# MLP activation transpose moved from the PE array and PSUM to VectorE 32x32 block transposes in SBUF, with new semaphores and a later ln_b load

A Trainium2 kernel in raw Bass, reviewed for correctness before it was run.

## The reference

~~~python
import math
import jax, jax.numpy as jnp
from jax import lax
import numpy as np
D_MODEL = 2048
BATCH = 1
SEQ = 256
DEPTH = 2
CHUNK = 64
N_MIXERS = 2
N_ATTN_LAYERS = (DEPTH + 1) // 2
N_SGU_LAYERS = DEPTH // 2
HEAD_DIM = 64
N_HEADS = D_MODEL // HEAD_DIM
N_KV_HEADS = 4
GROUP = N_HEADS // N_KV_HEADS
Q_WIDTH = N_HEADS * HEAD_DIM
KV_WIDTH = N_KV_HEADS * HEAD_DIM
QKV_WIDTH = Q_WIDTH + 2 * KV_WIDTH
WINDOW = 128
WINDOW_CHUNKS = WINDOW // CHUNK
BAND = WINDOW_CHUNKS * CHUNK
ROT_DIM = HEAD_DIM // 4
ROPE_THETA = 500000.0
NEG_INF = -1e30
SGU_BLOCK = 128
SGU_WIDTH = D_MODEL
SGU_GROUPS = 8
SGU_GROUP_DIM = SGU_WIDTH // SGU_GROUPS
D_FF = 4 * D_MODEL
NORM_EPS = 1e-6
POS_OFFSET_MAX = 65536
kernel_name = "hybrid_swa_sink_gmlp_trunk"
def rms_norm(x, g):
    xf = x.astype(jnp.float32)
    y = xf * lax.rsqrt(jnp.mean(xf * xf, axis=-1, keepdims=True) + NORM_EPS)
    return (y * g.astype(jnp.float32)).astype(x.dtype)
def partial_rotary(t, cos, sin):
    half = ROT_DIM // 2
    tr = t[..., :ROT_DIM].astype(jnp.float32)
    t1, t2 = tr[..., :half], tr[..., half:]
    rot = jnp.concatenate([t1 * cos - t2 * sin, t2 * cos + t1 * sin], axis=-1)
    return jnp.concatenate([rot.astype(t.dtype), t[..., ROT_DIM:]], axis=-1)
def chunk_band(t):
    parts = []
    for s in range(WINDOW_CHUNKS - 1, -1, -1):
        if s == 0:
            parts.append(t)
        else:
            pad = [(0, 0), (s, 0)] + [(0, 0)] * (t.ndim - 2)
            parts.append(jnp.pad(t[:, :-s], pad))
    return jnp.concatenate(parts, axis=2)
def sliding_window_sink_attention(h, positions, w_qkv, w_o, sinks):
    B, S, _ = h.shape
    n_chunks = S // CHUNK
    qkv = h @ w_qkv
    q = qkv[..., :Q_WIDTH].reshape(B, S, N_HEADS, HEAD_DIM)
    k = qkv[..., Q_WIDTH:Q_WIDTH + KV_WIDTH].reshape(B, S, N_KV_HEADS, HEAD_DIM)
    v = qkv[..., Q_WIDTH + KV_WIDTH:].reshape(B, S, N_KV_HEADS, HEAD_DIM)
    inv_freq = ROPE_THETA ** (-jnp.arange(0, ROT_DIM, 2, dtype=jnp.float32) / ROT_DIM)
    ang = positions.astype(jnp.float32)[..., None] * inv_freq
    cos = jnp.cos(ang)[:, :, None, :]
    sin = jnp.sin(ang)[:, :, None, :]
    q = partial_rotary(q, cos, sin)
    k = partial_rotary(k, cos, sin)
    q = q.reshape(B, n_chunks, CHUNK, N_KV_HEADS, GROUP, HEAD_DIM).astype(jnp.float32)
    kb = chunk_band(k.reshape(B, n_chunks, CHUNK, N_KV_HEADS, HEAD_DIM)).astype(jnp.float32)
    vb = chunk_band(v.reshape(B, n_chunks, CHUNK, N_KV_HEADS, HEAD_DIM)).astype(jnp.float32)
    shift_j = (WINDOW_CHUNKS - 1) - jnp.arange(BAND) // CHUNK
    valid = jnp.arange(n_chunks)[:, None] >= shift_j[None, :]
    scale = 1.0 / math.sqrt(HEAD_DIM)
    scores = jnp.einsum('bcqkgd,bcjkd->bckgqj', q, kb) * scale
    scores = jnp.where(valid[None, :, None, None, None, :], scores, NEG_INF)
    sink = sinks.astype(jnp.float32).reshape(1, 1, N_KV_HEADS, GROUP, 1, 1)
    m = jnp.maximum(jnp.max(scores, axis=-1, keepdims=True), sink)
    p = jnp.exp(scores - m)
    probs = p / (jnp.sum(p, axis=-1, keepdims=True) + jnp.exp(sink - m))
    o = jnp.einsum('bckgqj,bcjkd->bcqkgd', probs, vb)
    o = o.reshape(B, S, Q_WIDTH).astype(h.dtype)
    return o @ w_o
def chunked_spatial_gating(h, w_in, ln_g, ln_b, w_s, b_s):
    B, S, _ = h.shape
    z = jax.nn.gelu(h @ w_in)
    u, v = z[..., :SGU_WIDTH], z[..., SGU_WIDTH:]
    vf = v.astype(jnp.float32)
    mu = jnp.mean(vf, axis=-1, keepdims=True)
    var = jnp.mean(jnp.square(vf - mu), axis=-1, keepdims=True)
    vn = (vf - mu) * lax.rsqrt(var + NORM_EPS) * ln_g.astype(jnp.float32) + ln_b.astype(jnp.float32)
    vn = vn.reshape(B, S // SGU_BLOCK, SGU_BLOCK, SGU_GROUPS, SGU_GROUP_DIM)
    cidx = jnp.arange(SGU_BLOCK) // CHUNK
    mask = cidx[None, :] <= cidx[:, None]
    ws = jnp.where(mask[None], w_s.astype(jnp.float32), 0.0)
    sv = jnp.einsum('gij,bnjgc->bnigc', ws, vn) + b_s.astype(jnp.float32).T[:, :, None]
    gated = u.astype(jnp.float32) * sv.reshape(B, S, SGU_WIDTH)
    return gated.astype(h.dtype) @ w_out_placeholder_guard(w_s, gated) if False else None
def w_out_placeholder_guard(a, b):
    return a
def sgu_mixer(h, w_in, ln_g, ln_b, w_s, b_s, w_out):
    B, S, _ = h.shape
    z = jax.nn.gelu(h @ w_in)
    u, v = z[..., :SGU_WIDTH], z[..., SGU_WIDTH:]
    vf = v.astype(jnp.float32)
    mu = jnp.mean(vf, axis=-1, keepdims=True)
    var = jnp.mean(jnp.square(vf - mu), axis=-1, keepdims=True)
    vn = (vf - mu) * lax.rsqrt(var + NORM_EPS) * ln_g.astype(jnp.float32) + ln_b.astype(jnp.float32)
    vn = vn.reshape(B, S // SGU_BLOCK, SGU_BLOCK, SGU_GROUPS, SGU_GROUP_DIM)
    cidx = jnp.arange(SGU_BLOCK) // CHUNK
    mask = cidx[None, :] <= cidx[:, None]
    ws = jnp.where(mask[None], w_s.astype(jnp.float32), 0.0)
    sv = jnp.einsum('gij,bnjgc->bnigc', ws, vn) + b_s.astype(jnp.float32).T[:, :, None]
    gated = u.astype(jnp.float32) * sv.reshape(B, S, SGU_WIDTH)
    return gated.astype(h.dtype) @ w_out
def squared_relu_mlp(h, w_up, w_down):
    return jnp.square(jax.nn.relu(h @ w_up)) @ w_down
def setup_inputs(seed: int = 0) -> dict:
    key = jax.random.key(seed)
    ks = jax.random.split(key, 16)
    f32 = jnp.float32
    x = jax.random.normal(ks[0], (BATCH, SEQ, D_MODEL), f32)
    offsets = jax.random.randint(ks[1], (BATCH, 1), 0, POS_OFFSET_MAX, dtype=jnp.int32)
    positions = offsets + jnp.arange(SEQ, dtype=jnp.int32)[None, :]
    norm_gains = 1.0 + 0.05 * jax.random.normal(ks[2], (DEPTH, 4, D_MODEL), f32)
    attn_w_qkv = jax.random.normal(ks[3], (N_ATTN_LAYERS, D_MODEL, QKV_WIDTH), f32) * D_MODEL ** -0.5
    attn_w_o = jax.random.normal(ks[4], (N_ATTN_LAYERS, Q_WIDTH, D_MODEL), f32) * Q_WIDTH ** -0.5
    attn_sinks = jax.random.normal(ks[5], (N_ATTN_LAYERS, N_HEADS), f32)
    sgu_w_in = jax.random.normal(ks[6], (N_SGU_LAYERS, D_MODEL, 2 * SGU_WIDTH), f32) * D_MODEL ** -0.5
    sgu_ln_g = 1.0 + 0.05 * jax.random.normal(ks[7], (N_SGU_LAYERS, SGU_WIDTH), f32)
    sgu_ln_b = 0.02 * jax.random.normal(ks[8], (N_SGU_LAYERS, SGU_WIDTH), f32)
    sgu_w_s = jax.random.normal(ks[9], (N_SGU_LAYERS, SGU_GROUPS, SGU_BLOCK, SGU_BLOCK), f32) * SGU_BLOCK ** -0.5
    sgu_b_s = 0.1 * jax.random.normal(ks[10], (N_SGU_LAYERS, SGU_GROUPS, SGU_BLOCK), f32)
    sgu_w_out = jax.random.normal(ks[11], (N_SGU_LAYERS, SGU_WIDTH, D_MODEL), f32) * SGU_WIDTH ** -0.5
    mlp_w_up = jax.random.normal(ks[12], (DEPTH, D_MODEL, D_FF), f32) * D_MODEL ** -0.5
    mlp_w_down = jax.random.normal(ks[13], (DEPTH, D_FF, D_MODEL), f32) * D_FF ** -0.5
    return {"x": x, "positions": positions, "norm_gains": norm_gains,
            "attn_w_qkv": attn_w_qkv, "attn_w_o": attn_w_o, "attn_sinks": attn_sinks,
            "sgu_w_in": sgu_w_in, "sgu_ln_g": sgu_ln_g, "sgu_ln_b": sgu_ln_b,
            "sgu_w_s": sgu_w_s, "sgu_b_s": sgu_b_s, "sgu_w_out": sgu_w_out,
            "mlp_w_up": mlp_w_up, "mlp_w_down": mlp_w_down}
def reference(x, positions, norm_gains, attn_w_qkv, attn_w_o, attn_sinks,
              sgu_w_in, sgu_ln_g, sgu_ln_b, sgu_w_s, sgu_b_s, sgu_w_out,
              mlp_w_up, mlp_w_down):
    h = x
    for i in range(DEPTH):
        g = norm_gains[i]
        j = i // N_MIXERS
        a = rms_norm(h, g[0])
        if i % N_MIXERS == 0:
            a = sliding_window_sink_attention(a, positions, attn_w_qkv[j], attn_w_o[j], attn_sinks[j])
        else:
            a = sgu_mixer(a, sgu_w_in[j], sgu_ln_g[j], sgu_ln_b[j], sgu_w_s[j], sgu_b_s[j], sgu_w_out[j])
        h = h + rms_norm(a, g[1])
        c = squared_relu_mlp(rms_norm(h, g[2]), mlp_w_up[i], mlp_w_down[i])
        h = h + rms_norm(c, g[3])
    return h
_drawn_inputs = setup_inputs
def setup_inputs(seed=0):
    import zlib
    import numpy as np
    out = dict(_drawn_inputs(seed))
    spreads = {}
    factors = {'attn_sinks': 6.809, 'sgu_ln_b': 5.769}
    for name, (base, spread) in spreads.items():
        noise = np.random.default_rng([zlib.crc32(name.encode()), seed]).standard_normal(out[name].shape)
        drawn = base * np.exp(spread * noise) if base else spread * noise
        out[name] = __import__('jax').numpy.asarray(drawn.astype(out[name].dtype))
    for name, factor in factors.items():
        out[name] = (out[name] * factor).astype(out[name].dtype)
    return out
~~~

## The kernel before

This version passed the check below.

Parts that the change does not touch are left out, as marked.

~~~python
import math
from contextlib import ExitStack, contextmanager
import numpy as np
import concourse.bass as bass
from concourse import mybir
F32 = mybir.dt.float32
F32R = mybir.dt.float32r
I32 = mybir.dt.int32
ALU = mybir.AluOpType
ACT = mybir.ActivationFunctionType
AX_X = mybir.AxisListType.X
P = 128
SEQ = 256
TOK = SEQ // P
D = 2048
KB = D // P
COL = 512
NB = D // COL
SLAB_KB = 2
SLAB = SLAB_KB * COL
RAW_SLOTS = 4
SLOTS = 8
LEAD = 3
PAIRS = KB // SLAB_KB // 2
QUARTERS = 4
HEADS, HD, KVH = 32, 64, 4
GROUP = HEADS // KVH
PAIRED = GROUP // 2
CHUNK = 64
ROT = HD // 4
HALF = ROT // 2
THETA = 500000.0
SG = 8
SGD = D // SG
EPS = 1e-6
SCALE = 1.0 / math.sqrt(HD)
UNIT = [(0, 0), (1, 0), (2, 0), (0, 1), (1, 1), (2, 1), (3, 0), (3, 1)]
UNITS = len(UNIT)
B_KV, B_Q, B_WO = 0, 1, 5
B_MLP0 = B_WO + NB
B_V = B_MLP0 + 2 * NB * QUARTERS
B_U, B_OUT = B_V + NB, B_V + 2 * NB
B_MLP1 = B_V + 3 * NB
BLOCKS = B_MLP1 + 2 * NB * QUARTERS
T_MLP0 = 2 * UNITS
T_V = T_MLP0 + 2 * NB * QUARTERS
T_U = T_V + UNITS
T_MLP1 = T_U + 2 * NB + UNITS
TWO_PI = 2 * math.pi
PI_1 = 6.28125
PI_2 = float(np.float32(math.floor((TWO_PI - PI_1) * 2.0 ** 19) / 2.0 ** 19))
PI_3 = float(np.float32(TWO_PI - PI_1 - PI_2))
ROUNDER = 1.5 * 2.0 ** 23
PI_MAX = float(np.nextafter(np.float32(math.pi), np.float32(0)))
class Chain:
    def __init__(self, eng, sem):
        self.eng, self.sem, self.n = eng, sem, 0
    def link(self, ins):
        self.n = self.n + 1
        ins.then_inc(self.sem, 1)
        self.eng.wait_ge(self.sem, self.n)
# ... lines 62 to 68 left out
def trunk(nc, x, positions, gains, w_qkv, w_o, sinks, w_in, ln_g, ln_b, w_s, b_s, w_out, w_up, w_down, out):
    ctx = ExitStack()
    with ctx:
        def sb(name, shape, dt=F32):
            return ctx.enter_context(nc.sbuf_tensor(name, shape, dt))
        def bank(name):
            return ctx.enter_context(nc.psum_tensor(name, [P, COL], F32))
        def sem(name):
            return ctx.enter_context(nc.semaphore(name))
# ... lines 78 to 117 left out
        p_sum = sb("p_sum", [P, 2, PAIRED])
        den = sb("den", [P, 2, PAIRED])
        r_den = sb("r_den", [P, 2, PAIRED])
        stats = sb("stats", [P, TOK, NB, 6])
        moments = sb("moments", [P, TOK, 2])
        yf = y[:, :, :].rearrange("p t n -> p (t n)")
        k_sb = yf[:, 0:1024].rearrange("p (t n) -> p t n", t=TOK)
        kT = yf[:, 1024:2048].rearrange("p (g n) -> p g n", g=KVH)
        qT = yf[:, 2048:3072].rearrange("p (c h n) -> p c h n", c=4, h=PAIRED)
        k_cur = yf[:, 3072:3072 + SEQ]
        probs = [buf[:, 0:1024].rearrange("p (b n) -> p b n", b=2) for buf in (work, gain)]
        pT = work[:, 1024:2048].rearrange("p (b n) -> p b n", b=2)
        v_band = work[:, 2048:2816].rearrange("p (v n) -> p v n", v=3)
        v_cur = work[:, 2816:3008].rearrange("p (v n) -> p v n", v=3)
        ws_raw = s[:, :, :].rearrange("p t (g n) -> p (t g) n", n=P)
        lnb = work[:, 0:D]
        wsT = work[:, D:D + SG * P].rearrange("p (g n) -> p g n", g=SG)
        acc = [bank("acc0"), bank("acc1")]
        tb = [bank("t0"), bank("t1")]
        scores = ctx.enter_context(nc.psum_tensor("scores", [P, 2, COL], F32))
        sc = [scores[:, 0, :], scores[:, 1, :]]
        ob = [bank("o0"), bank("o1")]
        junk = ob[1]
        x_landed = [sem(f"x_landed{i}") for i in range(UNITS)]
        gains_landed = sem("gains_landed")
        pos_landed = sem("pos_landed")
        sinks_landed = sem("sinks_landed")
        ws_landed = sem("ws_landed")
        row_landed = [sem(f"row_landed{i}") for i in range(6)]
        slab_landed = [sem(f"slab_landed{i}") for i in range(RAW_SLOTS)]
        out_stored = sem("out_stored")
        consts_made = sem("consts_made")
        zeros_made = sem("zeros_made")
        pos_cast = sem("pos_cast")
        pos_filled = sem("pos_filled")
        hi_made = sem("hi_made")
        lo_made = sem("lo_made")
        slab_used = sem("slab_used")
        half_done = sem("half_done")
        acc_free = sem("acc_free")
        t_filled = sem("t_filled")
        t_hi = sem("t_hi")
        t_lo = sem("t_lo")
        h_ready = sem("h_ready")
        squared = sem("squared")
        y_squared = sem("y_squared")
        y_scaled = sem("y_scaled")
        norm_sum = sem("norm_sum")
        norm_mean = sem("norm_mean")
        norm_root = sem("norm_root")
        norm_done = sem("norm_done")
        small_filled = sem("small_filled")
        small_copied = sem("small_copied")
        angles_made = sem("angles_made")
        sincos_made = sem("sincos_made")
        qkv_evac = sem("qkv_evac")
        rotated = sem("rotated")
        kt_filled = sem("kt_filled")
        kt_copied = sem("kt_copied")
        qt_filled = sem("qt_filled")
        qt_copied_act = sem("qt_copied_act")
# ... lines 179 to 190 left out
        normed = sem("normed")
        gates_made = sem("gates_made")
        gates_ready = sem("gates_ready")
        gated = sem("gated")
        out_ready = sem("out_ready")
        dve_chain = sem("dve_chain")
        block = ctx.enter_context(nc.Block())
        def at_least(eng, sem_, value):
            if not isinstance(value, int) or value > 0:
                eng.wait_ge(sem_, value)
        def product_done(eng, blk, t):
            if t == 0:
                eng.wait_ge(half_done, blk + 1)
            else:
                eng.wait_ge(slab_used, (blk + 1) * (2 * PAIRS))
        def keys(c):
            return (CHUNK, 0) if c == 0 else (2 * CHUNK, (c - 1) * CHUNK)
        def slab_ahead(blk, i):
            i = i + 2 * LEAD
            return (blk, i) if i < 2 * PAIRS else (blk + 1, i - 2 * PAIRS)
        @block.sync
        def _(sp):
            def load_x(n):
                pair, t = UNIT[n]
                f = slice(pair * COL, (pair + 1) * COL)
                sp.dma_start(h[:, t, f], x[0].rearrange("(t p) n -> p t n", p=P)[:, t, f]).then_inc(x_landed[n], 16)
            def load_block(blk, w, col, kb0=0, slabs=range(2 * PAIRS)):
                rows = w.rearrange("(k p) n -> p k n", p=P)
                for i in slabs:
                    at_least(sp, lo_made, blk * (2 * PAIRS) + (i + 1 - RAW_SLOTS))
                    src = rows[:, bass.ds(kb0 + i * SLAB_KB, SLAB_KB), bass.ds(col, COL)]
                    sp.dma_start(w_raw[:, i % RAW_SLOTS, :].rearrange("p (k n) -> p k n", k=SLAB_KB), src
                                 ).then_inc(slab_landed[i % RAW_SLOTS], 16)
            def load_mlp(base, layer):
                for q0, q1 in ((0, 1), (1, QUARTERS)):
                    with sp.Fori(q0, q1) as q:
                        with sp.Fori(0, NB) as j:
# ... lines 228 to 246 left out
            for n in range(UNITS):
                t, c = n // NB, n % NB
                f = slice(c * COL, (c + 1) * COL)
                sp.wait_ge(out_ready, n + 1)
                sp.dma_start(out[0, t * P:(t + 1) * P, f], h[:, t, f]).then_inc(out_stored, 16)
            sp.wait_ge(out_stored, 16 * UNITS)
        @block.gpsimd
        def _(pool):
            nc.gpsimd.memset(ident[:, :], 0.0).then_inc(consts_made, 1)
            pool.wait_ge(consts_made, 1)
            nc.gpsimd.affine_select(out=ident[:, :], in_=ident[:, :], compare_op=ALU.not_equal, fill=1.0,
                                    base=0, pattern=[[-1, P]], channel_multiplier=1).then_inc(consts_made, 1)
            for i in range(HALF):
                f = float(np.float32(THETA) ** np.float32(-2.0 * i / ROT))
                nc.gpsimd.memset(freq[:, i:i + 1], f).then_inc(consts_made, 1)
            def load_row(n, dst, row):
                pool.dma_start(dst, row.partition_broadcast(P)).then_inc(row_landed[n], 16)
            pool.wait_ge(pt_filled, 2 * KVH)
            load_row(0, gain[:, :], gains[0, 1])
            pool.dma_start(bs_rows[:, :], b_s[0]).then_inc(ws_landed, 16)
            pool.wait_ge(y_scaled, 2 * NB)
            load_row(1, gain[:, :], gains[0, 3])
            load_row(3, lnb, ln_b[0])
            nc.gpsimd.memset(wsT[CHUNK:P, :, 0:CHUNK], 0.0).then_inc(ws_masked, 1)
            pool.wait_ge(y_scaled, 4 * NB)
            pool.wait_ge(h_ready, 2 * UNITS)
            load_row(2, gain[:, :], ln_g[0])
            pool.dma_start(ws_raw, w_s[0].rearrange("g i j -> i g j")).then_inc(ws_landed, 16)
            pool.wait_ge(normed, 2 * NB)
            load_row(4, gain[:, :], gains[1, 1])
            pool.wait_ge(y_scaled, 6 * NB)
            load_row(5, gain[:, :], gains[1, 3])
        @block.tensor
        def _(pe):
            def multiply_slab(blk, x_hi, x_lo, i, t, bank=acc):
                if i == 0 and not (isinstance(blk, int) and blk <= B_Q):
                    pe.wait_ge(acc_free, blk * 2 + (t - 1))
                if t == 0:
                    pe.wait_ge(lo_made, blk * (2 * PAIRS) + (i + 1))
                for k in range(SLAB_KB):
                    kb = i * SLAB_KB + k
                    tok = slice(t * P, (t + 1) * P)
                    col = slice(k * COL, (k + 1) * COL)
                    w1, w2 = w_hi[:, i % SLOTS, col], w_lo[:, i % SLOTS, col]
                    nc.tensor.matmul(bank[t][:, :], lhsT=x_hi[:, kb, tok], rhs=w1, start=(kb == 0), stop=False)
# ... lines 292 to 296 left out
                elif i == 2 * PAIRS - 1:
                    last.then_inc(half_done, 1)
            def multiply(blk, x_hi, x_lo, pair, t, between=None):
                multiply_slab(blk, x_hi, x_lo, 2 * pair, t)
                if between:
                    between()
                multiply_slab(blk, x_hi, x_lo, 2 * pair + 1, t)
            def transpose_s(t, use, ready, count):
                pe.wait_ge(ready, count)
                at_least(pe, t_lo, (use - 1) * 4)
# ... lines 307 to 309 left out
            def transpose_unit(n, use0, first_layer=False):
# ... lines 311 to 319 left out
                last.then_inc(t_filled, 1)
            def last_block(blk, use0=None):
                for pair in (0, 1):
                    for t in range(TOK):
# ... lines 324 to 335 left out
            def first_block(blk, use0, first_layer=False):
# ... lines 337 to 345 left out
                for step, (t, i) in enumerate(order):
                    pe.wait_ge(t_lo, (use0 + UNIT.index((i // 2, t))) * 4 + (i % 2 + 1) * SLAB_KB)
                    multiply_slab(blk, a_hi, a_lo, i, t, sc if first_layer else acc)
                    if step in units:
                        transpose_unit(units[step], use0, first_layer)
                h_base[0] += 0 if first_layer else UNITS
            h_base = [0]
            def plain_block(blk, x_hi, x_lo, hooks=None, between=None):
                for pair in range(PAIRS):
                    for half in range(TOK):
# ... lines 356 to 399 left out
            def attend(blk, g, x_hi, x_lo, in_o=False):
                transpose_q(g, 0)
                steps = {
                    (0, 0): [lambda: transpose_q(g, 1), lambda: score(g, 0)],
                    (1, 0): [lambda: score(g, 1)],
                    (1, 1): [lambda: transpose_p(g, 0)],
                    (2, 0): [lambda: weigh_v(g, 0)],
                    (2, 1): [lambda: transpose_p(g, 1)],
                    (3, 0): [lambda: weigh_v(g, 1)],
                }
                between = {}
                if in_o:
                    steps[2, 1] += [lambda: pe.wait_ge(o_lo, 2 * KVH - 1)]
                    between[3, 0] = lambda: weigh_v(g, 1)
                    steps[3, 0] = [lambda: pe.wait_ge(o_lo, 2 * KVH)]
                plain_block(blk, x_hi, x_lo, steps, between)
            def mlp(base, layer, use0, then):
                def up_to_b(q, j, t):
                    use = q * (2 * NB) + j * 2 + (use0 + UNITS + t)
                    transpose_s(t, use, squared, q * (2 * NB) + j * 2 + (2 * NB * QUARTERS * layer + t + 1))
                def both(q, j):
                    return {(0, 0): [lambda: up_to_b(q, j, 0)], (0, 1): [lambda: up_to_b(q, j, 1)]}
                def quarter(q, blk, first, then=None, last=False):
                    if first:
                        first_block(blk, use0)
                    else:
                        plain_block(blk, a_hi, a_lo)
                    with pe.Fori(1, NB) as j:
                        plain_block(blk + j, a_hi, a_lo, both(q, j - 1))
                    down(q, blk + NB, 0, both(q, NB - 1))
                    with pe.Fori(1, NB - 1 if last else NB) as j:
                        down(q, blk + (NB + j), j, None)
                    if last:
                        last_block(blk + 2 * NB - 1, then)
                def down(q, blk, j, hooks):
                    for pair in range(PAIRS):
                        if hooks and pair == PAIRS - 1:
                            pe.wait_ge(t_lo, q * (8 * NB) + 4 * (use0 + UNITS + 2 * NB))
                        for half in range(TOK):
                            multiply(blk, b_hi, b_lo, pair, half)
                            for step in (hooks or {}).get((pair, half), ()):
                                step()
                quarter(0, base, True)
                with pe.Fori(1, QUARTERS - 1) as q:
                    quarter(q, q * (2 * NB) + base, False)
                quarter(QUARTERS - 1, base + (QUARTERS - 1) * 2 * NB, False, then, True)
            pe.wait_ge(zeros_made, 1)
            idle_products(5)
            pe.wait_ge(consts_made, 2)
            pe.wait_ge(gains_landed, 16)
            nc.tensor.transpose(ob[0][:, 0:P], gain_rows[:, :], ident[:, :]).then_inc(small_filled, 1)
            first_block(B_KV, 0, first_layer=True)
            def transpose_k(t):
                pe.wait_ge(rotated, 1)
                for g in range(KVH):
                    last = nc.tensor.transpose(tb[t][:, g * P:(g + 1) * P], k_sb[:, t, g * P:(g + 1) * P],
                                               ident[:, :])
                last.then_inc(kt_filled, 1)
            plain_block(B_Q, a_hi, a_lo, {(1, 0): [lambda: transpose_k(0)], (1, 1): [lambda: transpose_k(1)]})
            pe.wait_ge(kt_copied, 2)
            with pe.Fori(0, KVH - 1) as g:
                attend(g + (B_Q + 1), g, a_hi, a_lo)
            pe.wait_ge(o_lo, 2 * (KVH - 1))
            attend(B_WO, KVH - 1, b_hi, b_lo, in_o=True)
# ... lines 464 to 498 left out
            def gated_ready():
                pe.wait_ge(t_lo, 4 * (T_U + 2 * NB))
            plain_block(B_OUT, b_hi, b_lo, {(0, 0): [lambda: u_to_b(NB - 1, 0)],
                                            (0, 1): [lambda: u_to_b(NB - 1, 1)],
# ... lines 503 to 508 left out
        def _(act):
            def split_slab(blk, i):
                act.wait_ge(slab_landed[i % RAW_SLOTS],
                            blk * (32 * PAIRS // RAW_SLOTS) + 16 * (i // RAW_SLOTS + 1))
                at_least(act, slab_used, blk * (2 * PAIRS) + (i + 1 - SLOTS))
                nc.scalar.activation(w_hi[:, i % SLOTS, :], w_raw[:, i % RAW_SLOTS, :], ACT.Copy).then_inc(hi_made, 1)
            def split_slabs(blk, pair):
                for i in (2 * pair, 2 * pair + 1):
                    split_slab(blk, i)
            def split_next(blk, *slabs):
                for i in slabs:
                    if not (isinstance(blk, int) and blk == BLOCKS - 1 and i + 2 * LEAD >= 2 * PAIRS):
# ... lines 521 to 523 left out
            def split_unit(n, use0, norm):
# ... lines 525 to 530 left out
                last.then_inc(t_hi, 1)
            def split_s(t, use, kb0):
                act.wait_ge(t_filled, use + 1)
                nc.scalar.activation(b_hi[:, bass.ds(kb0, 4), t * P:(t + 1) * P],
                                     tb[t][:, :].rearrange("p (k n) -> p k n", k=4), ACT.Copy).then_inc(t_hi, 1)
            def take_root(tok=slice(0, TOK)):
                norms[0] += 1
                act.wait_ge(norm_mean, norms[0])
                nc.scalar.activation(root[:, tok], mean_sq[:, tok], ACT.Sqrt).then_inc(norm_root, 1)
            norms = [0]
            def square_h(t, part):
                f = slice(part * D // 2, (part + 1) * D // 2)
                nc.scalar.activation(b_hi[:, 8 * part + 4 * t:8 * part + 4 * t + 4, :].rearrange("p k n -> p (k n)"),
                                     h[:, t, f], ACT.Square, accum_out=pre_ssq[:, part, t:t + 1]).then_inc(norm_sum, 1)
            def first_block(blk, use0, norm, evac, layer0=False):
                h0 = h_seen[0]
                h_seen[0] += 0 if layer0 else UNITS
                def square(t, part):
                    if layer0:
                        for pair in (2 * part, 2 * part + 1):
                            act.wait_ge(x_landed[UNIT.index((pair, t))], 16)
                    else:
                        act.wait_ge(h_ready, h0 + UNIT.index((2 * part + 1, t)) + 1)
                    square_h(t, part)
                if layer0:
# ... lines 556 to 588 left out
            h_seen = [0]
            def read_out(blk, t, dst, func):
                product_done(act, blk, t)
                return nc.scalar.activation(dst, acc[t][:, :], func, scale=r_in[:, t:t + 1])
            def square_y(blk, j, t, n):
                act.wait_ge(acc_free, blk * 2 + (t + 1))
                at_least(act, y_squared, j * TOK + (n + t))
                nc.scalar.activation(junk[:, :], y[:, t, bass.ds(j * COL, COL)], ACT.Square,
                                     accum_out=ssq[:, t, bass.ds(j, 1)]).then_inc(y_squared, 1)
            def product_to_y(base, j, n=None):
                for pair in range(PAIRS):
                    split_ahead(base + j, pair)
                if n is not None:
                    for t in range(TOK):
                        square_y(base + j, j, t, n)
            def last_block(blk, n, then=None):
                for pair in range(PAIRS - 1):
                    split_ahead(blk, pair)
                square_y(blk, NB - 1, 0, n)
                take_root(slice(0, 1))
                if then:
                    split_unit(0, *then)
                    split_unit(1, *then)
                square_y(blk, NB - 1, 1, n)
                take_root(slice(1, 2))
            def mlp(base, layer, use0, n, then):
                def up_tile(blk, t):
                    read_out(blk, t, s[:, t, :], ACT.Relu).then_inc(acc_free, 1)
                    act.wait_ge(acc_free, blk * 2 + (t + 1))
                    nc.scalar.activation(s[:, t, :], s[:, t, :], ACT.Square).then_inc(squared, 1)
                def up_evac(blk):
                    for t in range(TOK):
                        up_tile(blk, t)
                def up_splits(q, j):
                    for t in range(TOK):
                        split_s(t, q * (2 * NB) + j * 2 + (use0 + UNITS + t), j * 4)
                def quarter(q, blk, first, last):
                    if first:
                        first_block(blk, use0, 4 * layer + 2, lambda t: up_tile(blk, t))
                    else:
                        for pair in range(PAIRS):
                            split_ahead(blk, pair)
                        up_evac(blk)
                    with act.Fori(1, NB) as j:
                        split_ahead(blk + j, 0)
                        up_splits(q, j - 1)
                        for pair in range(1, PAIRS):
                            split_ahead(blk + j, pair)
                        up_evac(blk + j)
                    split_ahead(blk + NB, 0)
                    up_splits(q, NB - 1)
                    for pair in range(1, PAIRS):
                        split_ahead(blk + NB, pair)
                    if last:
                        for t in range(TOK):
                            square_y(blk + NB, 0, t, n)
                    if last:
                        with act.Fori(1, NB - 1) as j:
                            product_to_y(blk + NB, j, n)
                        last_block(blk + 2 * NB - 1, n, then)
                    else:
                        with act.Fori(1, NB) as j:
                            product_to_y(blk + NB, j)
                quarter(0, base, True, False)
                with act.Fori(1, QUARTERS - 1) as q:
                    quarter(q, q * (2 * NB) + base, False, False)
                quarter(QUARTERS - 1, base + (QUARTERS - 1) * 2 * NB, False, True)
            act.dma_start(gain_rows[:, :], gains.rearrange("l i (k p) -> (l i k) p", p=P)).then_inc(gains_landed, 16)
            act.dma_start(pos_i[:, :], positions[0].rearrange("(t p) -> t p", p=P)).then_inc(pos_landed, 16)
            act.wait_ge(consts_made, 2)
            nc.scalar.activation(warm[:, :], ident[:, 0:1], ACT.Sqrt)
            act.wait_ge(small_filled, 1)
            nc.scalar.activation(gain_cols[:, :], ob[0][:, 0:P], ACT.Copy).then_inc(small_copied, 1)
            act.wait_ge(small_copied, 1)
            def kv_evac(t):
# ... lines 664 to 673 left out
            def q_evac(blk, t):
                read_out(blk, t, s[:, t, :], ACT.Copy).then_inc(acc_free, 1)
            split_ahead(B_Q, 0)
            split_ahead(B_Q, 1)
# ... lines 678 to 741 left out
            def v_tile(j, t):
                read_out(j + B_V, t, y[:, t, bass.ds(j * COL, COL)], ACT.Gelu_apprx_tanh).then_inc(acc_free, 1)
            def v_evac(j):
                for t in range(TOK):
# ... lines 746 to 757 left out
            for i in range(2):
                full = sc[i][:, :].rearrange("p (g n) -> p g n", g=4)
                nc.scalar.activation(wsT[0:CHUNK, 4 * i:4 * i + 4, :], full[0:CHUNK], ACT.Copy)
                nc.scalar.activation(wsT[CHUNK:P, 4 * i:4 * i + 4, CHUNK:P], full[CHUNK:P, :, CHUNK:P],
                                     ACT.Copy).then_inc(small_copied, 1)
            act.wait_ge(small_filled, 3)
            nc.scalar.activation(bs_cols[:, :], ob[0][:, 0:SG], ACT.Copy).then_inc(small_copied, 1)
            for pair in range(1, PAIRS):
                split_ahead(B_U, pair)
# ... lines 767 to 787 left out
        def _(dve):
# ... lines 789 to 791 left out
            def split_slab(blk, i):
                dve.wait_ge(hi_made, blk * (2 * PAIRS) + (i + 1))
                nc.vector.tensor_tensor(w_lo[:, i % SLOTS, :], w_raw[:, i % RAW_SLOTS, :],
                                        w_hi[:, i % SLOTS, :].bitcast(F32), ALU.subtract).then_inc(lo_made, 1)
            def split_slabs(blk, pair):
                for i in (2 * pair, 2 * pair + 1):
                    split_slab(blk, i)
            def split_next(blk, *slabs):
                for i in slabs:
                    if not (isinstance(blk, int) and blk == BLOCKS - 1 and i + 2 * LEAD >= 2 * PAIRS):
                        split_slab(*slab_ahead(blk, i))
            def split_ahead(blk, pair):
                split_next(blk, 2 * pair, 2 * pair + 1)
            def split_unit(n, use0, norm):
                pair, t = UNIT[n]
                dve.wait_ge(t_hi, use0 + n + 1)
                for k in range(4):
                    kb = 4 * pair + k
                    tok = slice(t * P, (t + 1) * P)
                    nc.vector.scalar_tensor_tensor(
                        out=a_lo[:, kb, tok], in0=tb[n % 2][:, k * P:(k + 1) * P],
                        scalar=gain_cols[:, norm * KB + kb:norm * KB + kb + 1],
                        in1=a_hi[:, kb, tok].bitcast(F32), op0=ALU.mult, op1=ALU.subtract).then_inc(t_lo, 1)
            def split_s(t, use, kb0):
                dve.wait_ge(t_hi, use + 1)
                at = (slice(None), bass.ds(kb0, 4), slice(t * P, (t + 1) * P))
                nc.vector.tensor_tensor(b_lo[at], tb[t][:, :].rearrange("p (k n) -> p k n", k=4),
                                        b_hi[at].bitcast(F32), ALU.subtract).then_inc(t_lo, 4)
            def update_h(n, done=h_ready):
                pair, t = UNIT[n]
                f = slice(pair * COL, (pair + 1) * COL)
                last = pair == NB - 1
                nc.vector.scalar_tensor_tensor(out=h[:, t, f], in0=s[:, t, :] if last else y[:, t, f],
                                               scalar=r_out[:, t:t + 1],
                                               in1=h[:, t, f], op0=ALU.mult, op1=ALU.add).then_inc(done, 1)
            def mean(tok=slice(0, TOK)):
                norms[0] += 1
                nc.vector.tensor_scalar(mean_sq[:, tok], sum_sq[:, tok], 1.0 / D, EPS, ALU.mult, ALU.add
                                        ).then_inc(norm_mean, 1)
            def inverse(dst, tok=slice(0, TOK)):
                dve.wait_ge(norm_root, norms[0])
                nc.vector.reciprocal(dst[:, tok], root[:, tok]).then_inc(norm_done, 1)
            def first_block(blk, use0, norm, layer0=False):
                def update(n):
# ... lines 836 to 873 left out
            def tile_to_y(blk, j, add, t):
                dst = y[:, t, bass.ds(j * COL, COL)]
                product_done(dve, blk, t)
                if add:
                    nc.vector.tensor_tensor(dst, acc[t][:, :], dst, ALU.add).then_inc(acc_free, 1)
                else:
                    nc.vector.tensor_copy(dst, acc[t][:, :]).then_inc(acc_free, 1)
            def to_y(blk, j, add):
                for t in range(TOK):
                    tile_to_y(blk, j, add, t)
            def scale_y(j, t, n):
                dst = y[:, t, bass.ds(j * COL, COL)]
                dve.wait_ge(y_squared, j * TOK + (n + t + 1))
                nc.vector.tensor_tensor(dst, dst, gain[:, bass.ds(j * COL, COL)], ALU.mult).then_inc(y_scaled, 1)
            def scale_to_s(blk, t):
                dve.wait_ge(acc_free, 2 * blk + t + 1)
                nc.vector.tensor_tensor(s[:, t, :], y[:, t, D - COL:D], gain[:, D - COL:D], ALU.mult
                                        ).then_inc(y_scaled, 1)
            def product_to_y(blk0, j, add, n=None):
                for pair in range(PAIRS):
                    split_ahead(blk0 + j, pair)
                to_y(blk0 + j, j, add)
                if n is not None:
                    for t in range(TOK):
                        scale_y(j, t, n)
            def finish_y(blk0, add, n, then=None):
                with dve.Fori(1, NB - 1) as j:
                    product_to_y(blk0, j, add, n)
# ... lines 902 to 904 left out
                for t in range(TOK):
# ... lines 906 to 908 left out
                    tile_to_y(blk, NB - 1, add, t)
                    if not (t == 1 and then):
                        scale_to_s(blk, t)
                    else:
                        split_unit(1, *then)
                    dve.wait_ge(y_squared, n + 2 * (NB - 1) + t + 1)
                    link(nc.vector.tensor_reduce(sum_sq[:, tok], ssq[:, t, :], AX_X, ALU.add))
                    mean(tok)
                    if t == 1 and then:
                        scale_to_s(blk, t)
                    inverse(r_out, tok)
                    dve.wait_ge(norm_done, norms[0])
                    dve.wait_ge(y_scaled, n + 2 * (NB - 1) + t + 1)
                    for unit in range(3 * t, 3 * t + (3 if t == 0 or not then else 1)):
                        update_h(unit, h_ready if then else out_ready)
                    if not then:
                        update_h(UNIT.index((NB - 1, t)), out_ready)
            def mlp(base, layer, use0, n, then):
                def up_splits(q, j):
                    for t in range(TOK):
                        split_s(t, q * (2 * NB) + j * 2 + (use0 + UNITS + t), j * 4)
                def quarter(q, blk, first, last):
                    if first:
                        first_block(blk, use0, 4 * layer + 2)
                    else:
                        for pair in range(PAIRS):
                            split_ahead(blk, pair)
                    with dve.Fori(1, NB) as j:
                        split_ahead(blk + j, 0)
                        up_splits(q, j - 1)
                        for pair in range(1, PAIRS):
                            split_ahead(blk + j, pair)
                    split_ahead(blk + NB, 0)
                    up_splits(q, NB - 1)
                    for pair in range(1, PAIRS):
                        split_ahead(blk + NB, pair)
                    to_y(blk + NB, 0, not first)
                    if last:
                        for t in range(TOK):
                            scale_y(0, t, n)
                        finish_y(blk + NB, True, n, then)
                    else:
                        with dve.Fori(1, NB) as j:
                            product_to_y(blk + NB, j, not first)
                quarter(0, base, True, False)
                with dve.Fori(1, QUARTERS - 1) as q:
                    quarter(q, q * (2 * NB) + base, False, False)
                dve.wait_ge(row_landed[1 if layer == 0 else 5], 16)
                quarter(QUARTERS - 1, base + (QUARTERS - 1) * 2 * NB, False, True)
            def rotary_angles():
                dve.wait_ge(consts_made, 2 + HALF)
                for t in range(TOK):
                    last = nc.vector.tensor_scalar(ang[:, t, :], freq[:, :], pos_f[:, t:t + 1], None, ALU.mult)
                link(last)
                for i in range(2):
# ... lines 964 to 974 left out
                nc.vector.tensor_scalar(red[:, :, :, :], red[:, :, :, :], PI_MAX, -PI_MAX, ALU.min, ALU.max
                                        ).then_inc(angles_made, 1)
            nc.vector.memset(b_hi[:, 0:2, :].bitcast(F32), 0.0).then_inc(zeros_made, 1)
            dve.wait_ge(pos_landed, 16)
            nc.vector.tensor_copy(pos_rows[:, :], pos_i[:, :]).then_inc(pos_cast, 1)
# ... lines 980 to 983 left out
            def rotate(x, tiles, heads):
# ... lines 985 to 992 left out
                nc.vector.tensor_tensor(t1, part[0], part[1], ALU.subtract)
                nc.vector.tensor_tensor(t2, part[2], part[3], ALU.add).then_inc(rotated, 1)
            dve.wait_ge(sincos_made, 1)
            dve.wait_ge(qkv_evac, 2)
# ... lines 997 to 1015 left out
            def copy_cur(g):
                nc.vector.tensor_copy(k_cur, kT[:, bass.ds(g, 1), :].rearrange("p g n -> p (g n)"))
                nc.vector.tensor_copy(v_cur, v_band[:, :, bass.ds(g * HD, HD)]).then_inc(cur_copied, 1)
            def copy_qT(g):
                dve.wait_ge(qt_filled, g * 2 + 2)
# ... lines 1021 to 1053 left out
            LINKS = 2 * 4 + TOK
# ... lines 1055 to 1083 left out
            def v_stats(j):
                for t in range(TOK):
                    dve.wait_ge(acc_free, j * 2 + (2 * B_V + t + 1))
                    nc.vector.bn_stats(stats[:, t, bass.ds(j, 1), :].rearrange("p a n -> p (a n)"),
                                       y[:, t, bass.ds(j * COL, COL)]).then_inc(dve_chain, 1)
                    chain.n = chain.n + 1
            v_stats(0)
# ... lines 1091 to 1098 left out
            norms[0] += 1
            nc.vector.tensor_scalar(mean_sq[:, :], moments[:, :, 1], EPS, None, ALU.add).then_inc(norm_mean, 1)
            split_ahead(B_U, 0)
            inverse(r_out)
# ... lines 1103 to 1105 left out
            def layer_norm(c):
# ... lines 1107 to 1111 left out
                for t in range(TOK):
                    nc.vector.scalar_tensor_tensor(out=y[:, t, f], in0=y[:, t, f], scalar=r_out[:, t:t + 1],
                                                   in1=lnb[:, f], op0=ALU.mult, op1=ALU.add).then_inc(normed, 1)
            def gates_to_y(c):
                for t in range(TOK):
# ... lines 1117 to 1153 left out
INS = ("x", "positions", "norm_gains", "attn_w_qkv", "attn_w_o", "attn_sinks", "sgu_w_in", "sgu_ln_g", "sgu_ln_b",
       "sgu_w_s", "sgu_b_s", "sgu_w_out", "mlp_w_up", "mlp_w_down")
def kernel(**inputs):
# ... lines 1157 to 1160 left out
    for name in INS:
        a = np.ascontiguousarray(inputs[name])
        arrays[f"in_{name}"] = a
        args.append(nc.dram_tensor(f"in_{name}", a.shape, mybir.dt.from_np(a.dtype), kind="ExternalInput").ap())
    out = nc.dram_tensor("out_0", arrays["in_x"].shape, F32, kind="ExternalOutput").ap()
# ... lines 1166 to 1169 left out
~~~

## The change

The squared-ReLU activations of both MLPs are no longer transposed on TensorE through `tb`. VectorE turns `s` in 32x32 blocks into a scratch view `sT` of `work`. ScalarE then rounds `sT` into `b_hi`, and VectorE writes the remainder into `b_lo`. TensorE is left with no transposes of `s` in the MLP and waits on `b_ready` once per group of four K-blocks. The transpose-use counters shrink accordingly, and the `ln_b` row is loaded after MLP0 because it shares `work` with `sT`.

~~~diff
--- before.py
+++ after.py
@@ -42,9 +42,9 @@
 B_U, B_OUT = B_V + NB, B_V + 2 * NB
 B_MLP1 = B_V + 3 * NB
 BLOCKS = B_MLP1 + 2 * NB * QUARTERS
 T_MLP0 = 2 * UNITS
-T_V = T_MLP0 + 2 * NB * QUARTERS
+T_V = T_MLP0
 T_U = T_V + UNITS
 T_MLP1 = T_U + 2 * NB + UNITS
 TWO_PI = 2 * math.pi
 PI_1 = 6.28125
@@ -129,8 +129,9 @@
         pT = work[:, 1024:2048].rearrange("p (b n) -> p b n", b=2)
         v_band = work[:, 2048:2816].rearrange("p (v n) -> p v n", v=3)
         v_cur = work[:, 2816:3008].rearrange("p (v n) -> p v n", v=3)
         ws_raw = s[:, :, :].rearrange("p t (g n) -> p (t g) n", n=P)
+        sT = work[:, 0:4 * SEQ].rearrange("p (k n) -> p k n", k=4)
         lnb = work[:, 0:D]
         wsT = work[:, D:D + SG * P].rearrange("p (g n) -> p g n", g=SG)
         acc = [bank("acc0"), bank("acc1")]
         tb = [bank("t0"), bank("t1")]
@@ -159,8 +160,11 @@
         t_hi = sem("t_hi")
         t_lo = sem("t_lo")
         h_ready = sem("h_ready")
         squared = sem("squared")
+        s_turned = sem("s_turned")
+        b_hi_made = sem("b_hi_made")
+        b_ready = sem("b_ready")
         y_squared = sem("y_squared")
         y_scaled = sem("y_scaled")
         norm_sum = sem("norm_sum")
         norm_mean = sem("norm_mean")
@@ -202,8 +206,10 @@
             if t == 0:
                 eng.wait_ge(half_done, blk + 1)
             else:
                 eng.wait_ge(slab_used, (blk + 1) * (2 * PAIRS))
+        def up_index(layer, q, j):
+            return (layer * QUARTERS + q) * NB + j
         def keys(c):
             return (CHUNK, 0) if c == 0 else (2 * CHUNK, (c - 1) * CHUNK)
         def slab_ahead(blk, i):
             i = i + 2 * LEAD
@@ -265,13 +271,13 @@
             load_row(0, gain[:, :], gains[0, 1])
             pool.dma_start(bs_rows[:, :], b_s[0]).then_inc(ws_landed, 16)
             pool.wait_ge(y_scaled, 2 * NB)
             load_row(1, gain[:, :], gains[0, 3])
-            load_row(3, lnb, ln_b[0])
             nc.gpsimd.memset(wsT[CHUNK:P, :, 0:CHUNK], 0.0).then_inc(ws_masked, 1)
             pool.wait_ge(y_scaled, 4 * NB)
             pool.wait_ge(h_ready, 2 * UNITS)
             load_row(2, gain[:, :], ln_g[0])
+            load_row(3, lnb, ln_b[0])
             pool.dma_start(ws_raw, w_s[0].rearrange("g i j -> i g j")).then_inc(ws_landed, 16)
             pool.wait_ge(normed, 2 * NB)
             load_row(4, gain[:, :], gains[1, 1])
             pool.wait_ge(y_scaled, 6 * NB)
@@ -413,33 +419,25 @@
                     between[3, 0] = lambda: weigh_v(g, 1)
                     steps[3, 0] = [lambda: pe.wait_ge(o_lo, 2 * KVH)]
                 plain_block(blk, x_hi, x_lo, steps, between)
             def mlp(base, layer, use0, then):
-                def up_to_b(q, j, t):
-                    use = q * (2 * NB) + j * 2 + (use0 + UNITS + t)
-                    transpose_s(t, use, squared, q * (2 * NB) + j * 2 + (2 * NB * QUARTERS * layer + t + 1))
-                def both(q, j):
-                    return {(0, 0): [lambda: up_to_b(q, j, 0)], (0, 1): [lambda: up_to_b(q, j, 1)]}
                 def quarter(q, blk, first, then=None, last=False):
                     if first:
                         first_block(blk, use0)
                     else:
                         plain_block(blk, a_hi, a_lo)
                     with pe.Fori(1, NB) as j:
-                        plain_block(blk + j, a_hi, a_lo, both(q, j - 1))
-                    down(q, blk + NB, 0, both(q, NB - 1))
+                        plain_block(blk + j, a_hi, a_lo)
+                    first_down(q, blk + NB)
                     with pe.Fori(1, NB - 1 if last else NB) as j:
-                        down(q, blk + (NB + j), j, None)
+                        plain_block(blk + (NB + j), b_hi, b_lo)
                     if last:
                         last_block(blk + 2 * NB - 1, then)
-                def down(q, blk, j, hooks):
+                def first_down(q, blk):
                     for pair in range(PAIRS):
-                        if hooks and pair == PAIRS - 1:
-                            pe.wait_ge(t_lo, q * (8 * NB) + 4 * (use0 + UNITS + 2 * NB))
+                        pe.wait_ge(b_ready, up_index(layer, q, pair + 1))
                         for half in range(TOK):
                             multiply(blk, b_hi, b_lo, pair, half)
-                            for step in (hooks or {}).get((pair, half), ()):
-                                step()
                 quarter(0, base, True)
                 with pe.Fori(1, QUARTERS - 1) as q:
                     quarter(q, q * (2 * NB) + base, False)
                 quarter(QUARTERS - 1, base + (QUARTERS - 1) * 2 * NB, False, then, True)
@@ -618,11 +616,11 @@
                     nc.scalar.activation(s[:, t, :], s[:, t, :], ACT.Square).then_inc(squared, 1)
                 def up_evac(blk):
                     for t in range(TOK):
                         up_tile(blk, t)
-                def up_splits(q, j):
-                    for t in range(TOK):
-                        split_s(t, q * (2 * NB) + j * 2 + (use0 + UNITS + t), j * 4)
+                def s_to_b(q, j):
+                    act.wait_ge(s_turned, up_index(layer, q, j + 1))
+                    nc.scalar.activation(b_hi[:, bass.ds(j * 4, 4), :], sT, ACT.Copy).then_inc(b_hi_made, 1)
                 def quarter(q, blk, first, last):
                     if first:
                         first_block(blk, use0, 4 * layer + 2, lambda t: up_tile(blk, t))
                     else:
@@ -630,16 +628,18 @@
                             split_ahead(blk, pair)
                         up_evac(blk)
                     with act.Fori(1, NB) as j:
                         split_ahead(blk + j, 0)
-                        up_splits(q, j - 1)
-                        for pair in range(1, PAIRS):
-                            split_ahead(blk + j, pair)
+                        split_ahead(blk + j, 1)
+                        s_to_b(q, j - 1)
+                        split_ahead(blk + j, 2)
+                        split_ahead(blk + j, 3)
                         up_evac(blk + j)
                     split_ahead(blk + NB, 0)
-                    up_splits(q, NB - 1)
-                    for pair in range(1, PAIRS):
-                        split_ahead(blk + NB, pair)
+                    split_ahead(blk + NB, 1)
+                    s_to_b(q, NB - 1)
+                    split_ahead(blk + NB, 2)
+                    split_ahead(blk + NB, 3)
                     if last:
                         for t in range(TOK):
                             square_y(blk + NB, 0, t, n)
                     if last:
@@ -816,8 +816,15 @@
                 dve.wait_ge(t_hi, use + 1)
                 at = (slice(None), bass.ds(kb0, 4), slice(t * P, (t + 1) * P))
                 nc.vector.tensor_tensor(b_lo[at], tb[t][:, :].rearrange("p (k n) -> p k n", k=4),
                                         b_hi[at].bitcast(F32), ALU.subtract).then_inc(t_lo, 4)
+            def turn_s(dst):
+                for src in range(4):
+                    part = s[src * 32:src * 32 + 32, :, :].rearrange("p t (k n) -> p k t n", n=P)
+                    turned = sT[dst * 32:dst * 32 + 32, :, :].rearrange("p k (t n) -> p k t n", n=P)
+                    last = nc.vector.transpose(turned[:, :, :, src * 32:src * 32 + 32],
+                                               part[:, :, :, dst * 32:dst * 32 + 32])
+                return last
             def update_h(n, done=h_ready):
                 pair, t = UNIT[n]
                 f = slice(pair * COL, (pair + 1) * COL)
                 last = pair == NB - 1
@@ -923,26 +930,32 @@
                         update_h(unit, h_ready if then else out_ready)
                     if not then:
                         update_h(UNIT.index((NB - 1, t)), out_ready)
             def mlp(base, layer, use0, n, then):
-                def up_splits(q, j):
-                    for t in range(TOK):
-                        split_s(t, q * (2 * NB) + j * 2 + (use0 + UNITS + t), j * 4)
+                def s_to_b(q, j, blk):
+                    for slab in range(4):
+                        if slab == 0:
+                            dve.wait_ge(squared, up_index(layer, q, j + 1) * TOK)
+                        last = turn_s(slab)
+                        if slab == 3:
+                            last.then_inc(s_turned, 1)
+                        split_next(blk, slab)
+                    dve.wait_ge(b_hi_made, up_index(layer, q, j + 1))
+                    at = (slice(None), bass.ds(j * 4, 4))
+                    nc.vector.tensor_tensor(b_lo[at], sT, b_hi[at].bitcast(F32), ALU.subtract).then_inc(b_ready, 1)
                 def quarter(q, blk, first, last):
                     if first:
                         first_block(blk, use0, 4 * layer + 2)
                     else:
                         for pair in range(PAIRS):
                             split_ahead(blk, pair)
                     with dve.Fori(1, NB) as j:
-                        split_ahead(blk + j, 0)
-                        up_splits(q, j - 1)
-                        for pair in range(1, PAIRS):
-                            split_ahead(blk + j, pair)
-                    split_ahead(blk + NB, 0)
-                    up_splits(q, NB - 1)
-                    for pair in range(1, PAIRS):
-                        split_ahead(blk + NB, pair)
+                        s_to_b(q, j - 1, blk + j)
+                        split_ahead(blk + j, 2)
+                        split_ahead(blk + j, 3)
+                    s_to_b(q, NB - 1, blk + NB)
+                    split_ahead(blk + NB, 2)
+                    split_ahead(blk + NB, 3)
                     to_y(blk + NB, 0, not first)
                     if last:
                         for t in range(TOK):
                             scale_y(0, t, n)
~~~

## The check

The check is the build for the chip, then a run in the instruction-level simulator with its race detector on. The run must end, and the outputs must be finite and agree with the reference within bounds. The ways it can end:

A. it passes
B. a data race: two accesses to the same memory (SBUF, PSUM or DRAM) that nothing orders, a PSUM bank conflict among them
C. a semaphore race: a wait that different increments can meet, or an increment or clear that is not ordered with a wait and can change what the wait sees
D. deadlock or hang: instructions wait on each other for ever, whether the build finds the cycle, the simulator stops, or the run times out
E. NaN or inf turns up in an output or on the way
F. wrong values: finite, but they differ from the reference by more than the check allows
G. a read of memory that was never written or still holds another tile's data, or an access out of bounds
H. the build refuses the kernel: no space, an operand or instruction that the hardware rules do not allow, or a check of the builder such as low-precision accumulation
I. the chip stops the program with an error

## The review, before the run

**Index map.** `turn_s` sends `s[src*32+a, t, k*128+dst*32+b]` to `sT[dst*32+b, k, t*128+src*32+a]`. Hence `sT[p, k, t*128+n] = s[n, t, k*128+p]`, the layout `b_hi[:, 4j+k, tok]` needs. The 16 calls cover all 128 partitions and all 1024 columns, so nothing in `sT` is left unwritten. VectorE transposes only 32x32 blocks, per the Trainium skill's "VectorE: DVE Perf Modes", and each call gives it 32 partitions and runs of 32. The open point is whether the builder accepts three free dimensions there.

**Counts.**
- `squared` rises by 2 per up block. The wait `up_index(layer, q, j + 1) * TOK` is 2 for the first block and 64 for the last.
- `s_turned`, `b_hi_made` and `b_ready` each rise once per (layer, q, j), and every wait uses the same index.
- PE waits for `pair + 1` before slabs `2*pair` and `2*pair+1`, which are K-blocks 4·pair to 4·pair+3, exactly those that j = pair writes.
- `int + loop value` already appears in `blk + j` and `NB + j`.

**Transpose counters.** MLP uses of `tb` for `s` are gone, so `T_V = 16`, `T_U = 24`, `T_MLP1 = 40`. `t_filled`, `t_hi` and `t_lo` lose the same 32 uses per MLP, so 4 per use still holds.

**`s`.** VectorE reads after `squared` for both token tiles. ScalarE overwrites only in `up_evac`, after `s_to_b` waited on `s_turned`. That increment sits on the last of the 16 transposes in one in-order queue.

**`sT`.** ScalarE reads after `s_turned`; VectorE's subtract follows `b_hi_made`, so its same-engine read-after-write is closed. Rewriting `sT` for the next j follows ScalarE's read through `b_hi_made`. The subtract of trip j against `turn_s` of trip j+1 is only a same-engine write-after-read. No semaphore covers it: `squared` of the next block reaches back to slab 1 of the following block, one VectorE instruction before the subtract. In-order reads make it safe.

**`b_hi`, `b_lo`.** Earlier down products read them on PE. `up_evac(blk)` waits on `product_done` for the new quarter's first up block, which PE completes after them; VectorE inherits this through `squared`. ScalarE's `square_h` scratch writes precede through `norm_sum` and `norm_mean`.

**`work` aliases.** `lnb` overlaps `sT`, and its load now follows `y_scaled >= 16` and `h_ready >= 16`. The last `sT` readers are ordered before that by `b_ready`, the down product and `scale_y`. `wsT` starts at column 2048, beyond `sT`'s 1024, so the early memset is harmless. In MLP1, `layer_norm` finished with `lnb` long before. `probs[0]` is dead by MLP0. The VectorE wait on `row_landed[3]` is not shown; it must come after the V block's `update_h`, as the wait for row 2 already must.

**Deadlock.** In trip j, ScalarE splits slabs (blk+j, 6), (blk+j, 7), (blk+j+1, 0) and (blk+j+1, 1) before waiting on `s_turned`. VectorE needs only the first three for its last transpose. The fourth slab's load needs `lo_made` for (blk+j, 5), made in the previous trip. In the first down block, PE blocks at pair 3 alone, while ScalarE before `s_to_b` needs only pair 0. There is no cycle.

**Operands and numerics.** The subtract's two SBUF inputs both start at partition 0. The transpose moves fp32 unchanged, so the hi/lo split is as before. `b_lo[at]` now leaves the last dimension implicit, which should be accepted.

The place that deserves least trust is `nc.vector.transpose` on four-dimensional views with different input and output quadrants. The unacknowledged write-after-read on `sT` comes next.

Chances: A 72%, B 9%, C 1%, D 4%, E 1%, F 4%, G 1%, H 7%, I 1%.

Forecast: A

## The result

The version failed with a data race.

~~~text
RaceCondition: Single-core race (core 0)
WRITE(work) without proper synchronization with prior op READ(work) which is DVE instruction #374, but this WRITE is only synchronized with DVE instructions through #373.
Prior Instruction I-9797 : DVE TensorTensor out=[dt.float32r@b_lo_set:R[DVE_tmp_9808][[4096, 128], [1, 1024]]] in=[dt.float32@work_set:[[3072, 128], [1, 1024]], dt.float32@b_hi_set:R[DVE_tmp_9806][[4096, 128], [1, 1024]]] op=AluOpType.subtract  update:S[b_ready]++1
Current Instruction I-9756 : DVE StreamTranspose wait:S[squared]>=R[DVE_tmp_9753] out=[dt.float32@work_set:[[3072, 32], [128, 8], [1, 32]]] in=[dt.float32@s_set:[[1024, 32], [128, 4], [512, 2], [1, 32]]] 
~~~

## The repair

A later version passed the same check. Against the failing version:

~~~diff
--- before.py
+++ after.py
@@ -929,18 +929,19 @@
                     for unit in range(3 * t, 3 * t + (3 if t == 0 or not then else 1)):
                         update_h(unit, h_ready if then else out_ready)
                     if not then:
                         update_h(UNIT.index((NB - 1, t)), out_ready)
             def mlp(base, layer, use0, n, then):
                 def s_to_b(q, j, blk):
                     for slab in range(4):
                         if slab == 0:
                             dve.wait_ge(squared, up_index(layer, q, j + 1) * TOK)
+                            dve.wait_ge(lo_made, blk * (2 * PAIRS) + 4)
                         last = turn_s(slab)
                         if slab == 3:
                             last.then_inc(s_turned, 1)
                         split_next(blk, slab)
                     dve.wait_ge(b_hi_made, up_index(layer, q, j + 1))
                     at = (slice(None), bass.ds(j * 4, 4))
                     nc.vector.tensor_tensor(b_lo[at], sT, b_hi[at].bitcast(F32), ALU.subtract).then_inc(b_ready, 1)
                 def quarter(q, blk, first, last):
                     if first:
~~~

## Why

**The lines.** `s_to_b` on VectorE ends with the read `nc.vector.tensor_tensor(b_lo[at], sT, b_hi[at].bitcast(F32), ALU.subtract).then_inc(b_ready, 1)`. The next call opens with `dve.wait_ge(squared, up_index(layer, q, j + 1) * TOK)` and then `turn_s(0)`, which writes `sT` again. Only TensorE waits on `b_ready`. Between the subtract and that transpose, VectorE waits only on `hi_made` and `squared`, and neither chain reaches back to the subtract or to a later VectorE instruction.

**Which two instructions.** The flagged write is I-9756. It carries the `squared` wait, so it is the first transpose of a `turn_s(0)`. The prior read is I-9797, whose `b_lo` and `b_hi` addresses come from registers, so its `j` is a loop value. I-9797 has the higher number, so the pair fits a loop's back edge: the subtract of one `j` trip, then the first transpose of the next.

**Why "through #373".** Let b be the `blk` argument of the earlier call.
1. VectorE's last split before the subtract is `split_next(blk, 3)`. `slab_ahead(b, 3)` gives 3 + 6 = 9, which is slab (b+1, 1). It raises `lo_made` to 8(b+1) + 2.
2. SP loads slab (b+1, 5) after `at_least(sp, lo_made, blk * (2 * PAIRS) + (i + 1 - RAW_SLOTS))`, which is 8(b+1) + 2.
3. ScalarE's `split_ahead(blk + j, 3)` rounds slabs (b+1, 4) and (b+1, 5), so it waits for that load. It then runs `up_evac(blk + j)`, which raises `squared`.
4. The next `turn_s(0)` waits for that `squared`. The newest VectorE instruction it is known to follow is the split of (b+1, 1). The subtract comes right after that split, which agrees with #373 and #374.

TensorE's route reaches less far: finishing block b needs `lo_made` only to 8b + 8.

**What was lost.** Before the change, TensorE refilled `tb` after `at_least(pe, t_lo, (use - 1) * 4)`, a count raised by the subtract that had read that bank. Moving the transpose to VectorE, where the subtract already ran, removed this edge and put nothing in its place.

**The repair.** It adds one line, `dve.wait_ge(lo_made, blk * (2 * PAIRS) + 4)`. The new call's `blk` is b+1, so the value is 8(b+1) + 4. VectorE's `split_ahead(b, 2)` makes slabs (b+1, 2) and (b+1, 3), both after the subtract in its queue, and the second one meets the wait. The write is then ordered behind a VectorE instruction younger than the read.

At `s_to_b(q, NB - 1, blk + NB)` the same splits come from the loop's last trip. In quarters that do not start with `first_block`, the opening `split_ahead` calls already issue more than the value needs. The awaited increments are VectorE's own and earlier in its queue, so the wait cannot close a cycle there.

This is a real wait in the program, not a silenced check. It is indirect: it relies on VectorE finishing the subtract before the later split, as the detector's "through #373" reckoning does. Waiting on `b_ready >= up_index(layer, q, j)` would name the read itself (not run).

The repair has no other line, and that version passed. So the transposes' operands, the new counts, the index map and the later `ln_b` load stand as written.

**Not settled.** The message does not say which layer, quarter or trip was caught.

## On a chip

Harm on a chip is not shown and looks unlikely. The Trainium skill's "VectorE: DVE Perf Modes" makes an instruction wait until every earlier one has finished only when it is held. The subtract, the slab splits and the first transpose all start at partition 0, so by that rule neither the splits nor that transpose is held. What makes harm unlikely is that four slab splits stand between the read and the overwrite in one in-order queue. That page measures stale data only for a same-engine read after a write, not for this write after a read, so this is an inference from it and the code.

## The review in hindsight

The review found the exact place and even the exact distance. It wrote that "`squared` of the next block reaches back to slab 1 of the following block, one VectorE instruction before the subtract". It also wrote "No semaphore covers it". The step that went wrong is the next one: "In-order reads make it safe." That assumed the detector grants program order on one engine, and nothing checked it. B got 9% and the forecast was A.

The check asks for accesses that something orders, and the kernel shows how its own code meets that. `square_y` on ScalarE waits `at_least(act, y_squared, j * TOK + (n + t))` before it writes `junk` again, although ScalarE is the only engine that its visible lines show writing there at that point. `up_tile` waits on `acc_free`, which ScalarE itself has just raised, before squaring `s` in place. VectorE's `link` exists to wait on its own increments. The removed path also had `at_least(pe, t_lo, (use - 1) * 4)` before refilling the transposed buffer. Asking which line now does that job for `sT` gives `b_ready`, and searching its waiters gives TensorE alone.

The other findings on indices, counts, aliases and deadlock are borne out, since the repaired version passes with those lines unchanged.

## What to carry to other kernels

When a step moves from one engine to another, list the semaphore edges the old split carried, the one that protects reuse of the scratch buffer among them, and find each one's successor. In this run the race detector did not take VectorE's program order as ordering an overwrite after an earlier read, and it accepted a wait that reached a younger VectorE instruction. Trace the waits back to the newest instruction they cover: here, falling short by one was reported as a race.
